# Narrower block of ones in the constant table, with the SBUF buffers around it laid out again

A Trainium2 kernel in raw Bass, reviewed for correctness before it was run.

## The reference

~~~python
import math
import jax, jax.numpy as jnp
from jax import lax
import numpy as np
D_MODEL = 1024
BATCH = 1
SEQ = 256
DEPTH = 2
CTX_LEN = 256
GRID_W = 64
W_FOURIER = D_MODEL // 2
N_FOURIER_GROUPS = 4
W_SSM = D_MODEL // 2
SSM_GROUP = 16
N_SSM_GROUPS = W_SSM // SSM_GROUP
SSM_STATE = 64
DT_MIN = 1e-3
DT_MAX = 1e-1
D_FF = ((8 * D_MODEL // 3 + 255) // 256) * 256
N_EXPERTS = 8
TOP_K = 2
D_FF_EXPERT = 7 * D_MODEL // 2
N_DENSE = (DEPTH + 1) // 2
N_MOE = DEPTH // 2
OFF_SSM = W_FOURIER
OFF_GA = W_FOURIER + W_SSM
OFF_GB = OFF_GA + D_MODEL
IN_COLS = OFF_GB + D_MODEL
EPS = 1e-6
POS_BASE = 10000.0
kernel_name = 'fourier_s5_gated_moe_diffusion_block'
def rmsnorm(x, g):
    xf = x.astype(jnp.float32)
    y = xf * lax.rsqrt(jnp.mean(xf * xf, axis=-1, keepdims=True) + EPS)
    return (y * g.astype(jnp.float32)).astype(x.dtype)
def sincos_2d(rows, dim, dtype):
    t = jnp.arange(rows * GRID_W)
    r = (t // GRID_W).astype(jnp.float32)
    col = (t % GRID_W).astype(jnp.float32)
    quarter = dim // 4
    omega = 1.0 / (POS_BASE ** (jnp.arange(quarter, dtype=jnp.float32) / quarter))
    ar = r[:, None] * omega
    ac = col[:, None] * omega
    return jnp.concatenate([jnp.sin(ar), jnp.cos(ar), jnp.sin(ac), jnp.cos(ac)], axis=-1).astype(dtype)
def adaln(cond, w_mod, b_mod):
    return jnp.split(jax.nn.silu(cond) @ w_mod + b_mod, 6, axis=-1)
def fourier_mix(u):
    b, n, _ = u.shape
    ug = u.reshape(b, n, N_FOURIER_GROUPS, W_FOURIER // N_FOURIER_GROUPS).astype(jnp.float32)
    y = jnp.fft.fft2(ug, axes=(1, 3), norm='ortho').real
    return y.reshape(b, n, W_FOURIER).astype(u.dtype)
def zoh_discretise(a_re, a_im, log_dt, b_re, b_im):
    lam = lax.complex(a_re.astype(jnp.float32), a_im.astype(jnp.float32))
    dt = jnp.exp(log_dt.astype(jnp.float32))[:, None]
    lam_dt = lam * dt
    lam_bar = jnp.exp(lam_dt)
    b_mat = lax.complex(b_re.astype(jnp.float32), b_im.astype(jnp.float32))
    b_bar = ((lam_bar - 1.0) / lam)[..., None] * b_mat
    return lam_dt, lam_bar, b_bar
def _scan_op(e1, e2):
    a1, b1 = e1
    a2, b2 = e2
    return a1 * a2, a2 * b1 + b2
def diag_scan(bu, lam_bar, lam_dt, h0):
    n = bu.shape[1]
    a = jnp.broadcast_to(lam_bar, bu.shape)
    _, h = lax.associative_scan(_scan_op, (a, bu), axis=1)
    if h0 is not None:
        steps = jnp.arange(1, n + 1, dtype=jnp.float32)[:, None, None]
        h = h + jnp.exp(lam_dt[None] * steps)[None] * h0[:, None]
    return h
def s5_branch(u_ctx, u_lat, a_re, a_im, log_dt, b_re, b_im, c_re, c_im, d_skip, need_ctx):
    dtype = u_lat.dtype
    def groups(u):
        return u.reshape(u.shape[0], u.shape[1], N_SSM_GROUPS, SSM_GROUP).astype(jnp.float32)
    uc = groups(u_ctx)
    ul = groups(u_lat)
    d = d_skip.astype(jnp.float32).reshape(N_SSM_GROUPS, SSM_GROUP)
    y_lat = d * ul
    y_ctx = d * uc
    for direction in range(2):
        rev = direction == 1
        flip = (lambda t: jnp.flip(t, axis=1)) if rev else (lambda t: t)
        lam_dt, lam_bar, b_bar = zoh_discretise(a_re[direction], a_im[direction], log_dt[direction],
                                                b_re[direction], b_im[direction])
        c_mat = lax.complex(c_re[direction].astype(jnp.float32), c_im[direction].astype(jnp.float32))
        bu_c = jnp.einsum('blgh,gph->blgp', flip(uc).astype(jnp.complex64), b_bar)
        h_c = diag_scan(bu_c, lam_bar, lam_dt, None)
        bu_l = jnp.einsum('blgh,gph->blgp', flip(ul).astype(jnp.complex64), b_bar)
        h_l = diag_scan(bu_l, lam_bar, lam_dt, h_c[:, -1])
        y_lat = y_lat + flip(jnp.einsum('blgp,ghp->blgh', h_l, c_mat).real)
        if need_ctx:
            y_ctx = y_ctx + flip(jnp.einsum('blgp,ghp->blgh', h_c, c_mat).real)
    def finish(y):
        return jax.nn.gelu(y).reshape(y.shape[0], y.shape[1], W_SSM).astype(dtype)
    return (finish(y_ctx) if need_ctx else None), finish(y_lat)
def merge_branches(p, y_s, w_four, w_glu_a, w_glu_b, w_out):
    g_a = jax.nn.sigmoid(p[..., OFF_GA:OFF_GB])
    g_b = jax.nn.sigmoid(p[..., OFF_GB:])
    y_a = fourier_mix(p[..., :OFF_SSM]) @ w_four
    y_b = (y_s @ w_glu_a) * jax.nn.sigmoid(y_s @ w_glu_b)
    return (g_a * y_a + g_b * y_b) @ w_out
def token_mixer(a_ctx, a_lat, w_in, w_four, a_re, a_im, log_dt, b_re, b_im, c_re, c_im,
                d_skip, w_glu_a, w_glu_b, w_out, need_ctx):
    p_lat = a_lat @ w_in
    if need_ctx:
        p_ctx = a_ctx @ w_in
        s_ctx = p_ctx[..., OFF_SSM:OFF_GA]
    else:
        p_ctx = None
        s_ctx = a_ctx @ w_in[:, OFF_SSM:OFF_GA]
    y_ctx, y_lat = s5_branch(s_ctx, p_lat[..., OFF_SSM:OFF_GA], a_re, a_im, log_dt,
                             b_re, b_im, c_re, c_im, d_skip, need_ctx)
    out_lat = merge_branches(p_lat, y_lat, w_four, w_glu_a, w_glu_b, w_out)
    out_ctx = merge_branches(p_ctx, y_ctx, w_four, w_glu_a, w_glu_b, w_out) if need_ctx else None
    return out_ctx, out_lat
def swiglu(t, w_gate, w_up, w_down):
    return (jax.nn.silu(t @ w_gate) * (t @ w_up)) @ w_down
def moe_swiglu(t, w_router, b_router, w_gate, w_up, w_down):
    b, n, d = t.shape
    tok = t.reshape(b * n, d)
    logits = (tok @ w_router).astype(jnp.float32) + b_router.astype(jnp.float32)
    top_v, top_i = lax.top_k(logits, TOP_K)
    top_w = jax.nn.softmax(top_v, axis=-1)
    combine = jnp.sum(jax.nn.one_hot(top_i, N_EXPERTS, dtype=jnp.float32) * top_w[..., None], axis=1)
    combine = combine.astype(tok.dtype)
    out = jnp.zeros_like(tok)
    for e in range(N_EXPERTS):
        out = out + combine[:, e:e + 1] * swiglu(tok, w_gate[e], w_up[e], w_down[e])
    return out.reshape(b, n, d)
def channel_mixer(l, t, ffn_w_gate, ffn_w_up, ffn_w_down,
                  moe_w_router, moe_b_router, moe_w_gate, moe_w_up, moe_w_down):
    i = l // 2
    if l % 2 == 0:
        return swiglu(t, ffn_w_gate[i], ffn_w_up[i], ffn_w_down[i])
    return moe_swiglu(t, moe_w_router[i], moe_b_router[i], moe_w_gate[i], moe_w_up[i], moe_w_down[i])
def setup_inputs(seed: int = 0) -> dict:
    key = jax.random.key(seed)
    ks = jax.random.split(key, 32)
    f32 = jnp.float32
    def nrm(k, shape, scale):
        return scale * jax.random.normal(k, shape, f32)
    G, P, H = N_SSM_GROUPS, SSM_STATE, SSM_GROUP
    a_im_init = math.pi * jnp.arange(P, dtype=f32)
    return {
        'x': nrm(ks[0], (BATCH, SEQ, D_MODEL), 1.0),
        'c': nrm(ks[1], (BATCH, D_MODEL), 1.0),
        'ctx': nrm(ks[2], (BATCH, CTX_LEN, D_MODEL), 1.0),
        'c_ctx': nrm(ks[3], (D_MODEL,), 1.0),
        'w_mod': nrm(ks[4], (DEPTH, D_MODEL, 6 * D_MODEL), 0.5 * D_MODEL ** -0.5),
        'b_mod': nrm(ks[5], (DEPTH, 6 * D_MODEL), 0.02),
        'norm1_g': 1.0 + nrm(ks[6], (DEPTH, D_MODEL), 0.02),
        'norm2_g': 1.0 + nrm(ks[7], (DEPTH, D_MODEL), 0.02),
        'w_in': nrm(ks[8], (DEPTH, D_MODEL, IN_COLS), D_MODEL ** -0.5),
        'w_four': nrm(ks[9], (DEPTH, W_FOURIER, D_MODEL), W_FOURIER ** -0.5),
        'ssm_a_re': -0.5 + nrm(ks[10], (DEPTH, 2, G, P), 0.01),
        'ssm_a_im': a_im_init + nrm(ks[11], (DEPTH, 2, G, P), 0.01),
        'ssm_log_dt': jax.random.uniform(ks[12], (DEPTH, 2, G), f32, math.log(DT_MIN), math.log(DT_MAX)),
        'ssm_b_re': nrm(ks[13], (DEPTH, 2, G, P, H), (2 * H) ** -0.5),
        'ssm_b_im': nrm(ks[14], (DEPTH, 2, G, P, H), (2 * H) ** -0.5),
        'ssm_c_re': nrm(ks[15], (DEPTH, 2, G, H, P), (2 * P) ** -0.5),
        'ssm_c_im': nrm(ks[16], (DEPTH, 2, G, H, P), (2 * P) ** -0.5),
        'ssm_d': nrm(ks[17], (DEPTH, W_SSM), 1.0),
        'w_glu_a': nrm(ks[18], (DEPTH, W_SSM, D_MODEL), W_SSM ** -0.5),
        'w_glu_b': nrm(ks[19], (DEPTH, W_SSM, D_MODEL), W_SSM ** -0.5),
        'w_out': nrm(ks[20], (DEPTH, D_MODEL, D_MODEL), D_MODEL ** -0.5),
        'ffn_w_gate': nrm(ks[21], (N_DENSE, D_MODEL, D_FF), D_MODEL ** -0.5),
        'ffn_w_up': nrm(ks[22], (N_DENSE, D_MODEL, D_FF), D_MODEL ** -0.5),
        'ffn_w_down': nrm(ks[23], (N_DENSE, D_FF, D_MODEL), D_FF ** -0.5),
        'moe_w_router': nrm(ks[24], (N_MOE, D_MODEL, N_EXPERTS), D_MODEL ** -0.5),
        'moe_b_router': nrm(ks[25], (N_MOE, N_EXPERTS), 0.01),
        'moe_w_gate': nrm(ks[26], (N_MOE, N_EXPERTS, D_MODEL, D_FF_EXPERT), D_MODEL ** -0.5),
        'moe_w_up': nrm(ks[27], (N_MOE, N_EXPERTS, D_MODEL, D_FF_EXPERT), D_MODEL ** -0.5),
        'moe_w_down': nrm(ks[28], (N_MOE, N_EXPERTS, D_FF_EXPERT, D_MODEL), D_FF_EXPERT ** -0.5),
        'final_g': 1.0 + nrm(ks[29], (D_MODEL,), 0.02),
    }
def reference(x, c, ctx, c_ctx, w_mod, b_mod, norm1_g, norm2_g, w_in, w_four,
              ssm_a_re, ssm_a_im, ssm_log_dt, ssm_b_re, ssm_b_im, ssm_c_re, ssm_c_im, ssm_d,
              w_glu_a, w_glu_b, w_out, ffn_w_gate, ffn_w_up, ffn_w_down,
              moe_w_router, moe_b_router, moe_w_gate, moe_w_up, moe_w_down, final_g):
    rows = x.shape[1] // GRID_W
    h = x + sincos_2d(rows, D_MODEL, x.dtype)[None]
    z = ctx
    for l in range(DEPTH):
        need_ctx = l < DEPTH - 1
        sh1, sc1, g1, sh2, sc2, g2 = [m[:, None, :] for m in adaln(c, w_mod[l], b_mod[l])]
        csh1, csc1, cg1, csh2, csc2, cg2 = adaln(c_ctx, w_mod[l], b_mod[l])
        a_lat = rmsnorm(h, norm1_g[l]) * (1.0 + sc1) + sh1
        a_ctx = rmsnorm(z, norm1_g[l]) * (1.0 + csc1) + csh1
        o_ctx, o_lat = token_mixer(a_ctx, a_lat, w_in[l], w_four[l],
                                   ssm_a_re[l], ssm_a_im[l], ssm_log_dt[l],
                                   ssm_b_re[l], ssm_b_im[l], ssm_c_re[l], ssm_c_im[l], ssm_d[l],
                                   w_glu_a[l], w_glu_b[l], w_out[l], need_ctx)
        h = h + g1 * o_lat
        f_lat = rmsnorm(h, norm2_g[l]) * (1.0 + sc2) + sh2
        h = h + g2 * channel_mixer(l, f_lat, ffn_w_gate, ffn_w_up, ffn_w_down,
                                   moe_w_router, moe_b_router, moe_w_gate, moe_w_up, moe_w_down)
        if need_ctx:
            z = z + cg1 * o_ctx
            f_ctx = rmsnorm(z, norm2_g[l]) * (1.0 + csc2) + csh2
            z = z + cg2 * channel_mixer(l, f_ctx, ffn_w_gate, ffn_w_up, ffn_w_down,
                                        moe_w_router, moe_b_router, moe_w_gate, moe_w_up, moe_w_down)
    return rmsnorm(h, final_g)
_drawn_inputs = setup_inputs
def setup_inputs(seed=0):
    import zlib
    import numpy as np
    out = dict(_drawn_inputs(seed))
    spreads = {}
    factors = {'ctx': 64.0,
     'c_ctx': 64.0,
     'norm1_g': 8.0,
     'norm2_g': 3.573,
     'ssm_a_re': 64.0,
     'ssm_a_im': 43.576,
     'ssm_log_dt': 46.744,
     'ssm_b_re': 46.864,
     'ssm_b_im': 42.56,
     'ssm_c_re': 59.64,
     'ssm_c_im': 46.112,
     'moe_b_router': 4.614,
     'final_g': 8.531}
    for name, (base, spread) in spreads.items():
        noise = np.random.default_rng([zlib.crc32(name.encode()), seed]).standard_normal(out[name].shape)
        drawn = base * np.exp(spread * noise) if base else spread * noise
        out[name] = __import__('jax').numpy.asarray(drawn.astype(out[name].dtype))
    for name, factor in factors.items():
        out[name] = (out[name] * factor).astype(out[name].dtype)
    return out
~~~

## The kernel before

This version passed the check below.

Parts that the change does not touch are left out, as marked.

~~~python
from contextlib import ExitStack
import numpy as np
import concourse.bass as bass
from concourse import mybir
F32 = mybir.dt.float32
F32R = mybir.dt.float32r
I32 = mybir.dt.int32
U32 = mybir.dt.uint32
ALU = mybir.AluOpType
ACT = mybir.ActivationFunctionType
AX = mybir.AxisListType
P = 128
D = 1024
KD = D // P
CTX = 256
SEQ = 256
NT = CTX + SEQ
DEPTH = 2
WF = 512
MB = WF // P
CHUNK = 8
NCH = NT // CHUNK
ST = 64
SG = 16
FF = 2816
FB = FF // P
PARTS = (12, 10)
NE = 8
FE = 3584
FCH = FE // 512
EPS = 1e-6
RING = 3
MRING = 3
SLOT = 4096
PLACES = KD // 2 * (SEQ // 64 + 64)
NLAG = 2 * CHUNK - 1
GW = NLAG * SG
ADA_TILES = 12 * DEPTH
MOD_BATCH = (4, 8, 12, ADA_TILES)
FFN_MOD = 12
MOD_TILE = (0, 1, 2, 3, 4, 5, 7, 10, 11, 12, 13, 14)
MOD_BEHIND = (1, 2, 3, 4, 5, 6, 7, 10, 12, 13, 14, 15)
PAIR_TILE = (2, 4, 6, 11, 13, 15)
ROWS_TILE = (4, 11, 15)
ITS = 2 * MB
NBP = 5
READ_BUF = ((3, 2, 0, 1, 3, 2, 0, 1), (4, 5, 0, 1, 4, 5, 0, 1))
TURNED = ((0, 1, 2, 4, 6), (3, 5, 7))
HALF_C = NCH // 2
C_ID, C_ONE, C_SEL, C_E16, C_MC = 0, 128, 256, 264, 280
C_FIRST = 282
C_TRI, C_IOTA, C_CS, C_CN, C_SN = 282, 410, 666, 922, 1434
C_N = 1946
def constants():
    c = np.zeros((P, C_N), np.float32)
    p = np.arange(P)
    c[:, C_ID:C_ID + P] = np.eye(P)
    c[:, C_ONE:C_ONE + P] = 1.0
    c[:, C_TRI:C_TRI + P] = p[:, None] < p[None, :]
    c[:, C_E16:C_E16 + SG] = (p[:, None] % SG) == np.arange(SG)[None, :]
    c[:, C_IOTA:C_IOTA + 256] = np.arange(256)
    a = 2 * np.pi * np.outer(p, p) / P
    s = 1.0 / np.sqrt(float(SEQ * P))
    c[:, C_CS:C_CS + P] = np.cos(a) * s
    c[:, C_CS + P:C_CS + 2 * P] = np.sin(a) * s
    t = np.arange(SEQ)
    b = 2 * np.pi * (np.outer(t, t) % SEQ) / SEQ
    c[:, C_CN:C_CN + 512] = np.cos(b).reshape(2, P, SEQ).transpose(1, 0, 2).reshape(P, 512)
    c[:, C_SN:C_SN + 512] = -np.sin(b).reshape(2, P, SEQ).transpose(1, 0, 2).reshape(P, 512)
    for j in range(2):
        c[:, C_MC + j] = p // ST == j
    c[:, C_SEL:C_SEL + 8] = (p[:, None] % 32) == np.arange(8)[None, :]
    return c
def positions():
    t = np.arange(SEQ)
    q = D // 4
    omega = (1.0 / (np.float32(10000.0) ** (np.arange(q, dtype=np.float32) / np.float32(q)))).astype(np.float32)
    ar = (t // 64).astype(np.float32)[:, None] * omega
    ac = (t % 64).astype(np.float32)[:, None] * omega
    e = np.concatenate([np.sin(ar), np.cos(ar), np.sin(ac), np.cos(ac)], axis=-1).astype(np.float32)
    e = e.T.reshape(KD, P, SEQ).transpose(1, 0, 2)
    rows, cols = e[:, 0:KD // 2, ::64].reshape(P, -1), e[:, KD // 2:KD, 0:64].reshape(P, -1)
    return np.concatenate([rows, cols], axis=1)
def program(nc, a, out, bps, cks, gds, uds, yds):
    top = ExitStack()
    with top:
        def sem(name):
            return top.enter_context(nc.semaphore(name))
        def sb(stack, name, shape, dt=F32):
            return stack.enter_context(nc.sbuf_tensor(name, shape, dt))
        ps = top.enter_context(nc.psum_tensor("ps", [P, 8, 512], F32))
        con = sb(top, "con", [P, C_N])
        hT = sb(top, "hT", [P, KD, NT])
        modv = sb(top, "modv", [P, DEPTH, 48, 2])
        bmod = sb(top, "bmod", [P, DEPTH, 48])
        gains = sb(top, "gains", [P, 5, KD])
        nsc = sb(top, "nsc", [P, 4, KD, 2])
        rms = sb(top, "rms", [P, NT])
        epst = sb(top, "epst", [P, 1])
        pick = sb(top, "pick", [P, 15])
        L8 = sb(top, "L8", [P, 3, 32])
        wrt = sb(top, "wrt", [P, KD, NE])
        brt = sb(top, "brt", [P, NE])
        dskip = sb(top, "dskip", [P, DEPTH, MB])
        mrow = sb(top, "mrow", [P, 512])
        modf = modv[:].rearrange("p l a c -> p (l a) c")
        bmodf = bmod[:].rearrange("p l a -> p (l a)")
        ident = con[:, C_ID:C_ID + P]
        ones = con[:, C_ONE:C_ONE + P]
        cond_in = sem("cond_in")
        con_in = sem("con_in")
        vectors_in = sem("vectors_in")
        inputs_in = sem("inputs_in")
        placed = sem("placed")
        table_in = sem("table_in")
        raw_in = sem("raw_in")
        ahead_in = [sem(f"ahead_in{i}") for i in range(2)]
        params_in = sem("params_in")
        landed = [sem(f"landed{i}") for i in range(RING)]
        dve_step = sem("dve_step")
        act_step = sem("act_step")
        silu_c_ready = sem("silu_c_ready")
        mod_bank_zero = sem("mod_bank_zero")
        mod_rows_done = sem("mod_rows_done")
# ... lines 125 to 264 left out
        SLOT_OF = {("w_in", 0, 0): 2, ("mod", 0, 6): 1, ("w_in", 0, 4): 1, ("mod", 0, 7): 0, ("w_in", 0, 5): 0,
# ... lines 266 to 268 left out
        FFN_SLOT = (0, 2, 1)
# ... lines 270 to 312 left out
        moe_order += [("down", FCH - 1)]
        moe_at = {k: i for i, k in enumerate(moe_order)}
        def tile_src(key):
            n, l, i = key
            if n == "mod":
                return a["w_mod"][i]
            if n in ("w_in", "w_out"):
                return a[n][l, i]
            if n in ("w_four", "w_glu_a", "w_glu_b"):
                return a[n][l]
            if n[:3] == "ffn":
                return a[n][i]
            if n == "bp":
                return bps[i]
            return cks[l * 2 + i]
        lows = ExitStack()
        aTl = sb(lows, "aTl", [P, KD, NT], F32R)
        ringl = [sb(lows, f"ringl{i}", [P, SLOT], F32R) for i in range(RING)]
        lows.close()
        early = ExitStack()
        aT = sb(early, "aT", [P, KD, NT])
        ring = [sb(early, f"ring{i}", [P, SLOT]) for i in range(RING)]
        silu_c = sb(early, "silu_c", [P, KD, 2])
        silu4 = sb(early, "silu4", [P, KD, 4, 8])
        mid = ExitStack()
        mix = ExitStack()
        zt = sb(mix, "zt", [P, CHUNK, 2, 32])
        lam1 = sb(mix, "lam1", [P, 2, 2 * 32])
        wv = sb(mix, "wv", [P, 2, 2 * 32])
        raw = sb(mix, "raw", [P, 2, 2, 32, SG])
        tmp = sb(mix, "tmp", [P, 32 * SG])
        masks = ExitStack()
        LBs = [sb(masks, f"LB{i}", [P, 4, 2, 32]) for i in range(ITS)]
        masks.close()
        later = ExitStack()
        aT2 = sb(later, "aT2", [P, KD, SEQ])
        later.close()
        mixed = ExitStack()
        Gh = sb(mixed, "Gh", [P, KD, SEQ], F32R)
        mixed.close()
        BP0 = sb(mix, "BP0", [P, 2, 4, P])
        BWs = sb(mix, "BWs", [P, 4, 2, P])
        mixed_low = ExitStack()
        Gl = sb(mixed_low, "Gl", [P, KD, NT], F32R)
        mixed_low.close()
        G = sb(mix, "G", [P, KD, NT])
        pack_lows = ExitStack()
        packl = sb(pack_lows, "packl", [P, MB, NT], F32R)
        pack_lows.close()
        pack = sb(mix, "pack", [P, MB, NT])
        out_high = ExitStack()
        OHs = sb(out_high, "OHs", [P, 2, SLOT], F32R)
# ... lines 365 to 367 left out
        OW = sb(out0_high, "OW", [P, 2, SLOT], F32R)
# ... lines 369 to 385 left out
        GR = sb(mix, "GR", [P, 2 * SLOT])
        G2 = GR[:, 0:SLOT].rearrange("p (k t) -> p k t", k=KD)
        R3 = GR[:, SLOT:2 * SLOT]
        Q = R3.rearrange("p (a m c) -> p a m c", a=4, m=4)
# ... lines 390 to 397 left out
        four_lows.close()
        uF = sb(mix, "uF", [P, MB, NT])
        prep = ExitStack()
        BPh = [sb(prep, f"BPh{i}", [P, 2, 4, P]) for i in range(NBP - 1)]
        prep.close()
        turns = ExitStack()
        BW1 = sb(turns, "BW1", [P, 4, 2, P])
        turns.close()
        reads = ExitStack()
        sb(reads, "under", [P, 1024])
        CWh = [sb(reads, f"CWh{i}", [P, 2, 4, (CHUNK + 1) * SG]) for i in range(2)]
        reads.close()
        out_high2 = ExitStack()
        OH0 = sb(out_high2, "OH0", [P, SLOT], F32R)
        out_high2.close()
        H = sb(mix, "H", [P, NCH + 1, 2, 32])
        sc1 = sb(mix, "sc1", [P, 2, 32])
        sc2 = sb(mix, "sc2", [P, 2, 32])
        cw_ = 2 * 4 * (CHUNK + 1) * SG
        blocks_third = ExitStack()
        GH4 = sb(blocks_third, "GH4", [P, D], F32R)
        sb(blocks_third, "left4", [P, cw_ - D])
        GH5 = sb(blocks_third, "GH5", [P, D], F32R)
        blocks_third.close()
        BLOCKS = [("ga", 0, m) for m in range(2, 8)] + [("f", 0, m) for m in range(4)] + [("gb", 0, m) for m in range(8)]
        BLOCK_HIGH = [GA0] + [GAs[i % 4] for i in range(9)] + [GH0, GH1, GH2, GH1, GH4, GH5, GH4, GH5]
        GATES = BLOCKS.index(("gb", 0, 0))
        work = ExitStack()
        CWs = [sb(work, f"CW{i}", [P, 2, 4, (CHUNK + 1) * SG]) for i in range(2)]
        CWs += [GR[:, SLOT - i * cw_:SLOT - i * cw_ + cw_].rearrange("p (r g c) -> p r g c", r=2, g=4) for i in (1, 2)]
        CWs += CWh
        Gs = sb(work, "Gs", [P, 2, GW])
        work.close()
        stage = sb(mix, "stage", [P, MB, NT])
        sb(mix, "behind", [P, 2 * cw_ + 2 * GW - MB * NT])
        aTh0 = sb(mix, "aTh0", [P, KD, NT], F32R)
        mix.close()
        BPs = [BP0] + BPh
        BPa = [aT[:, 2 * i:2 * i + 2, :].rearrange("p k (h g c) -> p (k h g c)", h=1, g=4)
               .rearrange("p (r g c) -> p r g c", r=2, g=4) for i in range(4)]
        def powers_buffer(l, n):
            if l == 0:
                return BPs[n % NBP][:]
            return BPa[n - 2] if 2 <= n < 6 else BP0[:]
        GLU_HIGH = ([FHs[4 + m][:] for m in range(4)] + [FHs[m][:] for m in range(4)]
                    + [aTh0[:, m, :] for m in range(4)] + [FHs[m][:] for m in range(4)])
        GLU_TILE = ("w_glu_b", "w_glu_a")
        FOUR_HIGH = [aTh0[:, 4 + m, :] for m in range(4)] + [FHs[m][:] for m in range(4)]
        def block_weights(i):
            name, _, m = BLOCKS[i]
            key = ("w_in", 0, {"ga": 2 + m // 4, "f": 0, "gb": 4 + m // 4}[name])
# ... lines 449 to 455 left out
        SQ = sb(squares, "SQ", [P, KD, NT])
# ... lines 457 to 464 left out
        FWH = [sb(ffn, "FWH0", [P, SLOT], F32R), FWH1]
        hidh1 = sb(ffn, "hidh1", [P, max(PARTS) - 8, NT], F32R)
        ffn.close()
        mid.close()
        early.close()
        moe = ExitStack()
        XGh = sb(moe, "XGh", [P, KD, 2 * P], F32R)
        XGl = sb(moe, "XGl", [P, KD, 2 * P], F32R)
        hTh = sb(moe, "hTh", [P, 2, 4, P], F32R)
        hTl = sb(moe, "hTl", [P, 2, 4, P], F32R)
        mring = [sb(moe, f"mring{i}", [P, SLOT]) for i in range(MRING)]
        WH = [sb(moe, f"WH{i}", [P, SLOT], F32R) for i in range(2)]
        WL = [sb(moe, f"WL{i}", [P, SLOT], F32R) for i in range(2)]
        ftokh = sb(moe, "ftokh", [P, 2, D], F32R)
        ftokl = sb(moe, "ftokl", [P, 2, D], F32R)
        lg = sb(moe, "lg", [P, 2, NE])
        mx = sb(moe, "mx", [P, 2, 8])
        mi = sb(moe, "mi", [P, 2, 8], U32)
        mif = sb(moe, "mif", [P, 2, 8])
        wt = sb(moe, "wt", [P, 2, 4])
        oh = sb(moe, "oh", [P, 2, 2, NE])
        sel = sb(moe, "sel", [P, 2, NE])
        comb = sb(moe, "comb", [P, 2, NE + 2])
        rank = sb(moe, "rank", [P, 2, NE + 2])
        cnt = sb(moe, "cnt", [P, 1])
        cnti = sb(moe, "cnti", [P, 1], I32)
        S = sb(moe, "S", [P, 2, 2 * P], F32R)
        wtok = sb(moe, "wtok", [P, 2, 2])
        SelT = sb(moe, "SelT", [P, 2, SEQ], F32R)
        wslot = sb(moe, "wslot", [P, 2])
        gs = sb(moe, "gs", [P, 2, 512])
        hd = sb(moe, "hd", [P, 2, 512])
        yeh = sb(moe, "yeh", [P, D], F32R)
        yel = sb(moe, "yel", [P, D], F32R)
        moe.close()
        tail = ExitStack()
        fin = sb(tail, "fin", [P, KD, SEQ])[:]
        tail.close()
        mlanded = [sem(f"mlanded{i}") for i in range(MRING)]
        down_done = sem("down_done")
        logits_done = sem("logits_done")
        weights_exp = sem("weights_exp")
        top_ready = sem("top_ready")
        sel_ready = sem("sel_ready")
        rank_done = sem("rank_done")
        rank_ready = sem("rank_ready")
        count_ready = sem("count_ready")
        ftok_done = sem("ftok_done")
        ftok_high = sem("ftok_high")
# ... lines 514 to 532 left out
        first_half = sem("first_half")
        block = top.enter_context(nc.Block())
        shared = [("S", j) for j in range(4)] + [("T", c) for c in range(5)] + [("W", 0), ("T", 5)]
        misc_order = ([(0,) + m_ for m_ in shared] + [(0, "T", 6)] + [(1,) + m_ for m_ in shared]
                      + [(1, "G", 0), (1, "G", 1), (1, "T", 6), (1, "G", 2), (1, "G", 3)])
        MISC = len(misc_order)
        FIRST = 5
        FTOK_BANK = (0, 1, 2, 4)
        TILES = len(moe_order)
        HALF = SLOT // 2
# ... lines 543 to 572 left out
        def _(sp):
            sp.dma_start(silu_c[:], a["cT"]).then_inc(cond_in, 16)
            sp.dma_start(con[:, 0:C_FIRST], a["con"][:, 0:C_FIRST]).then_inc(con_in, 16)
            def ring_load(key):
                n = stream_at[key]
# ... lines 578 to 580 left out
                if n == RING:
                    for i, key_ in enumerate((("mod", 0, 3), ("w_in", 0, 1))):
                        sp.dma_start(GR[:, SLOT * i:SLOT * i + SLOT], tile_src(key_)).then_inc(ahead_in[i], 16)
                    sp.dma_start(raw[:].rearrange("p a r c h -> p (a r c h)"), a["bc"][0]).then_inc(raw_in, 16)
                    sp.dma_start(con[:, C_FIRST:C_N], a["con"][:, C_FIRST:C_N]).then_inc(inputs_in, 16)
                    for t, name in ((dskip, "dskip"), (wrt, "wrt"), (brt, "brt")):
                        sp.dma_start(t[:], a[name]).then_inc(inputs_in, 16)
# ... lines 588 to 671 left out
            for q in range(4):
                sp.wait_ge(out_ready, 2 * q + 2)
                sp.dma_start(out[:, 2 * q:2 * q + 2, :], fin[:, 2 * q:2 * q + 2, :]).then_inc(out_stored, 16)
            sp.wait_ge(out_stored, 16 * 4)
        @block.scalar
        def _(act):
# ... lines 678 to 701 left out
            def masked(l, n):
# ... lines 703 to 711 left out
                for c in range(2):
                    nc.scalar.activation(LBs[n][:].rearrange("p g r (c h) -> p c r g h", c=2)[:, c],
                                         raw[:, 0, :, c0:c0 + 4, :], ACT.Copy,
                                         scale=con[:, C_MC + c:C_MC + c + 1]).then_inc(b_masked, 1)
            def turned(l, n):
                mh, q = n // 4, n % 4
                b = 0 if n in TURNED[0] else 1
                BW = (BWs, BW1)[b]
# ... lines 720 to 1030 left out
            def take_weights(pas, i, par, to):
                b, _, u = misc_use(pas, i, ("W", 0), par)
                act.wait_ge(misc_done, u + 1)
                nc.scalar.activation(wslot[:, to:to + 1], ps[:, 6 + b, SEQ:SEQ + 1], ACT.Copy)
                nc.scalar.activation(SelT[:, to, :], ps[:, 6 + b, 0:SEQ], ACT.Copy).then_inc(misc_taken[b], 1)
            def xg_high(g):
                return XGh[:, 2 * g:2 * g + 2, :].rearrange("p a c -> p (a c)")
# ... lines 1038 to 1096 left out
            for m in range(KD):
                act.wait_ge(last_added, m + 1)
                nc.scalar.activation(fin[:, m, :], hT[:, m, CTX:NT], ACT.Square).then_inc(last_squared, 1)
            act.wait_ge(last_sums, 1)
            nc.scalar.activation(rms[0:ST, 0:P], ps[0:ST, 4, 0:P], ACT.Sqrt, scale=1.0 / D,
                                 bias=epst[0:ST, 0:1]).then_inc(root_ready, 1)
        @block.vector
        def _(dve):
            V = nc.vector
# ... lines 1106 to 1118 left out
            BIG = 12582912.0
# ... lines 1120 to 1423 left out
            def hidden_low(m, m0):
                dve.wait_ge(hid_high, m + 1)
                V.tensor_tensor(hidl[:, m - m0, :], hid[:, m - m0, :],
                                hidh(m - m0).bitcast(F32), ALU.subtract).then_inc(hid_low, 1)
            def residual(key, l, m, gate, lo, squares=True):
                bank, free = arrived(dve, key)
                for s_ in range(lo // CTX, 2):
# ... lines 1431 to 1462 left out
            for l in range(DEPTH):
# ... lines 1464 to 1508 left out
                UN = 8
                sb0 = scans[0]
                def scan(lo, hi):
                    with dve.Fori(lo, hi) as i:
                        for u in range(UN):
                            now = H[:, bass.ds(i * UN + (HALF_C * l + u), 1), :, :].rearrange("p o r c -> p (o r) c")
                            nxt = H[:, bass.ds(i * UN + (HALF_C * l + u + 1), 1), :, :].rearrange("p o r c -> p (o r) c")
                            if u:
                                dve.wait_ge(scan_step, sb0 + i * (4 * UN) + 4 * u)
                            V.tensor_tensor(sc1[:], now, l8r, ALU.mult).then_inc(scan_step, 1)
                            V.tensor_tensor(sc2[:, ::-1, :], now, l8x, ALU.mult).then_inc(scan_step, 1)
                            dve.wait_ge(scan_step, sb0 + i * (4 * UN) + 4 * u + 1)
                            V.tensor_tensor(sc1[:], sc1[:], nxt, ALU.add).then_inc(scan_step, 1)
                            dve.wait_ge(scan_step, sb0 + i * (4 * UN) + 4 * u + 3)
                            V.tensor_tensor(nxt, sc1[:], sc2[:], ALU.add).then_inc(scan_step, 1)
                        dve.wait_ge(scan_step, sb0 + i * (4 * UN) + 4 * UN)
                if l == 0:
# ... lines 1526 to 1653 left out
            for t in range(2):
                for j in range(2):
                    link(V.tensor_scalar(oh[:, t, j, :], iota[:, 0:NE], mif[:, t, j:j + 1], None, ALU.is_equal))
            V.tensor_tensor(sel[:], oh[:, :, 0, :], oh[:, :, 1, :], ALU.add).then_inc(sel_ready, 1)
            dve.wait_ge(sel_ready, 1)
            V.tensor_tensor(wt[:, :, 0:1], mx[:, :, 1:2], mx[:, :, 0:1], ALU.subtract).then_inc(top_ready, 1)
# ... lines 1660 to 1666 left out
            features_low(1, 2)
            dve.wait_ge(rank_done, 1)
            link(V.tensor_tensor(rank[:, :, 0:NE], rank[:, :, 0:NE], ps[:, 7, 16:32].rearrange("p (a e) -> p a e", a=2), ALU.add))
            link(V.reduce_max(cnt[:], ps[:, 7, 32:40], AX.X))
# ... lines 1671 to 1775 left out
            dve.wait_ge(count_ready, 1)
            most = dve.value_load(cnti[0:1, 0:1], min_val=0, max_val=SEQ)
            pairs_of(dve, 0, lambda i: pair(0, i))
            with dve.If(most > P):
# ... lines 1780 to 1794 left out
            for m in range(KD):
                V.scalar_tensor_tensor(fin[:, m, :], hT[:, m, CTX:NT], gains[:, 4, m:m + 1], ps[:, 5, 0:SEQ],
                                       ALU.mult, ALU.mult).then_inc(out_ready, 1)
        @block.tensor
        def _(pe):
            mm = nc.tensor.matmul
            def mod_sums(t):
# ... lines 1802 to 1810 left out
                for k in range(KD):
                    g = 32 * (k % 4)
                    last = mm(ps[g:g + 8, 2, :], silu4[:, k, t % 4, :], wv[:, k, :],
                              start=(t % 4 == 0 and k < 4), stop=(t % 4 == 3 and k >= 4), skip_group_check=True)
                last.then_inc(mod_rows_done, 1)
            def mod_pair(t):
                pe.wait_ge(mod_step, 2 * KD * (t - FFN_MOD + 1))
                pe.wait_ge(mod_rows_taken, t // 4)
                for i in (t - 1, t):
                    for v in range(2):
                        g, r = 32 * (2 * (i % 2) + v), 2 * (i % 4) + v
                        last = mm(ps[g:g + 8, 2, :], pick[:, 7 - r:15 - r], acc[:, i % 2, v, :],
                                  start=(i % 4 < 2), stop=(i % 4 >= 2), skip_group_check=True)
                last.then_inc(mod_rows_done, 2)
            def mod_turn(t):
# ... lines 1826 to 1831 left out
                for q in range(4):
                    last = mm(cols[:, q], mrow[:, P * q:P * q + P],
                              con[:, C_SEL:C_SEL + 8].rearrange("p (t c) -> p t c", c=2), start=True, stop=True)
                last.then_inc(mod_cols_done, 1)
            def turn(l, n):
                b = powers_buffer(l, n)
                pe.wait_ge(powers_made, ITS * l + n + 1)
                for r in range(2):
                    bank = bank_for(pe, ("turn", l, n, r))
                    for g in range(4):
                        last = nc.tensor.transpose(bank[:, P * g:P * g + P], b[:, r, g, :], ident)
                    last.then_inc(side_done, 1)
            def lags(l, n):
# ... lines 1845 to 1851 left out
                for r in range(2):
                    for g in range(4):
                        rows = slice(32 * g, 32 * g + 32)
                        last = mm(bank[rows, o:o + P], LBs[n][:, g, r, :], CWs[b][:, r, g, s_:s_ + P],
                                  start=(q == 0 and r == 0), stop=(q == 3 and r == 1), skip_group_check=True)
                last.then_inc(lags_done, 1)
            pe.wait_ge(silu_c_ready, 1)
# ... lines 1859 to 1922 left out
                    mm(bank, wh[:, k, :], aTh0[:, 4 + k, :], start=(k == 0), stop=False)
                for k in range(MB):
                    pe.wait_ge(glu_rest, k + 1)
                    mm(bank, wh[:, k, :], packl[:, k, :], start=False, stop=False)
                pe.wait_ge(glu_w_low, i + 1)
                for k in range(MB):
                    last = mm(bank, wl[:, k, P * m:P * m + P], aTh0[:, 4 + k, :], start=False, stop=(k == MB - 1))
                last.then_inc(dense_done, 1)
            def sums(l, n):
                g0 = 2 if (l, n) == (1, 1) else 0
                bank = bank_for(pe, ("ss", l, n))
                for k in range(KD):
                    pe.wait_ge(sq_ready, KD * (2 * l + n) + k + 1)
                    for g in range(g0, 4):
                        x = SQ if (l, n) == (0, 1) else aT
                        last = mm(bank[32 * g:32 * g + 32, 0:P], ones[:, 0:32], x[:, k, P * g:P * g + P],
                                  start=(k == 0), stop=(k == KD - 1))
                last.then_inc(dense_done, 1)
            def inverse_rows(l, n):
                g0 = 2 if (l, n) == (1, 1) else 0
                rows = slice(32 * g0, P)
                bank = bank_for(pe, ("inv", l, n))
                pe.wait_ge(inv_ready, 2 * l + n + 1)
                for g in range(g0, 4):
                    last = mm(bank[:, P * g:P * g + P], ident[rows, 32 * g:32 * g + 1].to_broadcast([P - 32 * g0, P]),
                              rms[rows, 0:P], start=True, stop=True)
                last.then_inc(dense_done, 1)
            def keep_on(bank, n):
                for _ in range(n):
                    mm(bank[:, 0:256], ident, con[:, 0:256], start=True, stop=True)
            for t in range(2):
                mod_sums(t)
            pe.wait_ge(con_in, 16)
            sums(0, 0)
            mod_sums(2)
            idle_bank = bank_for(pe, ("u", 0, 0))
            keep_on(idle_bank, 8)
            mod_sums(3)
            keep_on(idle_bank, 1)
            mod_turn(3)
            inverse_rows(0, 0)
            keep_on(idle_bank, 5)
            def split_outputs():
                banks = [bank_for(pe, ("out", 1, m)) for m in range(8)]
                highs = [v.rearrange("p (k c) -> p k c", k=KD) for v in (OH0[:], OHs[:, 1, :])]
                lows_ = [ringl[slot_at[stream_at[out_tiles[h]]]][:].rearrange("p (k c) -> p k c", k=KD) for h in range(2)]
                for h in range(2):
                    pe.wait_ge(w_high, len(split_tiles) + h + 1)
                    for k in range(KD):
                        pe.wait_ge(mixed_high, KD + k + 1)
                        for m in range(4):
                            mm(banks[4 * h + m][:, 0:SEQ], highs[h][:, k, P * m:P * m + P], Gh[:, k, :],
                               start=(k == 0), stop=False)
                for h in range(2):
                    pe.wait_ge(w_low, len(split_tiles) + h + 1)
                    for m in range(4):
                        for k in range(KD):
                            mm(banks[4 * h + m][:, 0:SEQ], lows_[h][:, k, P * m:P * m + P], Gh[:, k, :],
                               start=False, stop=False)
                        for k in range(KD):
                            pe.wait_ge(mixed_rest, KD + k + 1)
                            last = mm(banks[4 * h + m][:, 0:SEQ], highs[h][:, k, P * m:P * m + P], Gl[:, k, CTX:NT],
                                      start=False, stop=(k == KD - 1))
                        last.then_inc(dense_done, 1)
# ... lines 1987 to 2079 left out
            for l in range(DEPTH):
# ... lines 2081 to 2111 left out
                def first_transform():
                    pe.wait_ge(inputs_in, 4 * 16)
                    for m in range(4):
                        taken(pe, ("f", l, m))
                        for t in range(2 * l, 4):
                            product(("dft1", l, m, t), [(uF[:, m, P * t:P * t + P], con[:, C_CS:C_CS + 256])], 256)
                def second_transform():
                    for m in range(4):
# ... lines 2120 to 2135 left out
                for m in range(4):
# ... lines 2137 to 2139 left out
                    for d in range(2):
                        bank = bank_for(pe, ("E", l, m, d))
                        for g in range(4):
                            for r in range(2):
                                o = (2 * g + r) * NCH
                                for c in range(2):
# ... lines 2146 to 2148 left out
                                    if d:
                                        u_ = u_.rearrange("p (s c) -> p s c", s=2)[:, :, ::-1]
                                        o_ = o_.rearrange("p (s c) -> p s c", s=2)
                                    last = mm(o_, w[:, d, g, r, rows], u_, start=True, stop=True)
                        last.then_inc(side_done, 1)
                if l == 0:
# ... lines 2155 to 2183 left out
                for mh in range(2):
# ... lines 2185 to 2189 left out
                    for i in range(8):
                        m, g = 2 * mh + i // 4, i % 4
                        for d in range(2):
                            for r in range(2):
                                for c in range(2):
# ... lines 2195 to 2200 left out
                                    mm(o_, w[rows, i // 4, d, r, g, :], h_, start=((i, d, r) == (0, 0, 0)),
                                       stop=False, skip_group_check=True)
                    if mh == 0:
                        pe.wait_ge(toep_in, 16 * CHUNK * (l + 1))
                    for i in range(8):
                        m, g = 2 * mh + i // 4, i % 4
                        for c in range(2):
                            q = 8 * m + 2 * g + c
                            last = mm(banks[c][:, NCH * i:NCH * i + NCH], R3[:, P * q:P * q + P],
                                      pack4[:, m, 2 * g + c, :], start=False, stop=(i == 7), skip_group_check=True)
                            if i == 7:
                                last.then_inc(side_done, 1)
# ... lines 2213 to 2288 left out
            for k in range(KD):
                pe.wait_ge(a_ready, (2 * DEPTH - 1) * KD + k + 1)
                for t in range(2):
                    last = mm(ps[:, 7 - t, 0:NE], aT[:, k, CTX + P * t:CTX + P * t + P], wrt[:, k, :],
                              start=(k == 0), stop=(k == KD - 1))
                if k == KD - 1:
                    last.then_inc(logits_done, 1)
                for t in range(2):
                    last = nc.tensor.transpose(ps[:, FTOK_BANK[2 * t + k // 4], P * (k % 4):P * (k % 4) + P],
                                               aT[:, k, CTX + P * t:CTX + P * t + P], ident)
                    if k % 4 == 3:
                        last.then_inc(ftok_done, 1)
            keep_on(idle_bank, 5)
            pe.wait_ge(sel_ready, 1)
            tri = con[:, C_TRI:C_TRI + P]
            mm(ps[:, 7, 16:24], tri, sel[:, 0, :], start=True, stop=True)
            mm(ps[:, 7, 24:32], ones, sel[:, 0, :], start=True, stop=False)
            mm(ps[:, 7, 24:32], tri, sel[:, 1, :], start=False, stop=True)
            mm(ps[:, 7, 32:40], ones, sel[:, 0, :], start=True, stop=False)
            mm(ps[:, 7, 32:40], ones, sel[:, 1, :], start=False, stop=True).then_inc(rank_done, 1)
            keep_on(idle_bank, 3)
            pe.wait_ge(ftok_low, 2)
            def misc(pas, i, what, par=0):
                b, n, _ = misc_use(pas, i, what, par)
                if not (pas == 0 and i == "before" and what in (("G", 0), ("G", 1))):
                    pe.wait_ge(misc_taken[b], n)
                return ps[:, 6 + b, :]
            def gather(pas, i, g, par=0):
                bank = misc(pas, i, ("G", g), par)
                for k in range(2):
                    o = P * (2 * g + k)
                    for n, (f, t) in enumerate(((ftokh, 0), (ftokl, 0), (ftokh, 1), (ftokl, 1))):
                        last = mm(bank[:, 2 * P * k:2 * P * k + 2 * P], f[:, t, o:o + P], S[:, t, :],
                                  start=(n == 0), stop=(n == 3))
                last.then_inc(misc_done, 1)
            def turn_weights(pas, i, par, of):
                bank = misc(pas, i, ("W", 0), par)
                for t in range(2):
                    nc.tensor.transpose(bank[:, P * t:P * t + P], S[:, t, P * of:P * of + P].bitcast(F32), ident)
                for t in range(2):
                    last = mm(bank[:, SEQ:SEQ + 1], S[:, t, P * of:P * of + P].bitcast(F32), wtok[:, t, of:of + 1],
                              start=(t == 0), stop=(t == 1))
                last.then_inc(misc_done, 1)
            def turn_hidden(pas, i, x, c, par):
                bank = misc(pas, i, ("T", c), par)
                pe.wait_ge(hid_ready, x * FCH + c + 1)
                for j in range(4):
                    last = nc.tensor.transpose(bank[:, P * j:P * j + P], hd[:, c % 2, P * j:P * j + P], ident)
                last.then_inc(misc_done, 1)
            def scatter(pas, i, j, par, of):
                bank = misc(pas, i, ("S", j), par)
                for i_ in range(2):
                    m = 2 * j + i_
                    for y, part in enumerate((yeh, yel)):
                        last = mm(bank[:, 256 * i_:256 * i_ + 256], part[:, P * m:P * m + P], SelT[:, of, :],
                                  start=(y == 0), stop=(y == 1))
                last.then_inc(misc_done, 1)
# ... lines 2346 to 2367 left out
            def pair(pas, i):
                for par in range(2):
# ... lines 2370 to 2372 left out
                    for t, (kind, c) in enumerate(moe_order):
# ... lines 2374 to 2381 left out
                        else:
                            outs = [(ps[:, 2 * (c % 2) + (kind == "up"), :],
                                     [((XGh[:, k, P * par:P * par + P], XGl[:, k, P * par:P * par + P]), 512 * k)
                                      for k in range(KD)], True, True)]
                            if kind == "gate" and c >= 2:
                                pe.wait_ge(hid_ready, x * FCH + c - 1)
# ... lines 2388 to 2436 left out
            pe.wait_ge(count_ready, 1)
            most = pe.value_load(cnti[0:1, 0:1], min_val=0, max_val=SEQ)
            gathered(0, "before", 0)
            pairs_of(pe, 0, lambda i: pair(0, i))
            with pe.If(most > P):
                begin(1)
                gathered(1, "before", 0)
                pairs_of(pe, 1, lambda i: pair(1, i))
                pe.wait_ge(ye_low, 4 * NE)
            for j in range(4):
                pe.wait_ge(ye_low, 2 * NE - 1 + j // 2)
                for i_ in range(2):
                    m = 2 * j + i_
                    for y, part in enumerate((yeh, yel)):
                        last = mm(ps[:, j, 256 * i_:256 * i_ + 256], part[:, P * m:P * m + P], SelT[:, 1, :],
                                  start=(y == 0), stop=(y == 1))
                last.then_inc(last_done, 1)
            for k in range(KD):
                pe.wait_ge(last_squared, k + 1)
                for g in range(2):
                    last = mm(ps[32 * g:32 * g + 32, 4, 0:P], ones[:, 0:32], fin[:, k, P * g:P * g + P],
                              start=(k == 0), stop=(k == KD - 1))
            last.then_inc(last_sums, 1)
            pe.wait_ge(last_inverse, 1)
            for g in range(2):
                last = mm(ps[:, 5, P * g:P * g + P], ident[0:ST, 32 * g:32 * g + 1].to_broadcast([ST, P]),
                          rms[0:ST, 0:P], start=True, stop=True)
            last.then_inc(last_spread, 1)
def layout(x, c, ctx, c_ctx, w_mod, b_mod, norm1_g, norm2_g, w_in, w_four, ssm_a_re, ssm_a_im, ssm_log_dt,
           ssm_b_re, ssm_b_im, ssm_c_re, ssm_c_im, ssm_d, w_glu_a, w_glu_b, w_out, ffn_w_gate, ffn_w_up,
           ffn_w_down, moe_w_router, moe_b_router, moe_w_gate, moe_w_up, moe_w_down, final_g):
    def cut(w, rows, cols):
        lead = w.shape[:-2]
        k, n = w.shape[-2:]
        w = w.reshape(*lead, k // P, P, n // cols, cols)
        nl = len(lead)
        w = w.transpose(*range(nl), nl + 2, nl + 1, nl, nl + 3)
        return w.reshape(*lead, n // cols, P, (k // P) * cols)
    def vec(v):
        v = v.reshape(*v.shape[:-1], v.shape[-1] // P, P)
        return np.moveaxis(v, -1, 0)
    r = {"con": constants(), "pos": positions()}
    tok = np.concatenate([ctx[0], x[0]], axis=0)
    r["xT"] = tok.T.reshape(KD, P, NT).transpose(1, 0, 2)
# ... lines 2481 to 2510 left out
def declare(nc, arrays):
    a = {k: nc.dram_tensor("in_" + k, v.shape, F32, kind="ExternalInput").ap() for k, v in arrays.items()}
    out = nc.dram_tensor("out", (P, KD, SEQ), F32, kind="ExternalOutput").ap()
    bps = nc.dram_tensor("bps", (2, P, SLOT), F32, kind="Internal").ap()
    cks = nc.dram_tensor("cks", (2 * DEPTH, P, SLOT), F32, kind="Internal").ap()
    gds = nc.dram_tensor("gds", (DEPTH, MB, P, GW), F32, kind="Internal").ap()
    uds = nc.dram_tensor("uds", (DEPTH, MB, P, NT), F32, kind="Internal").ap()
    yds = nc.dram_tensor("yds", (DEPTH, MB, P, NT), F32, kind="Internal").ap()
    program(nc, a, out, bps, cks, gds, uds, yds)
def kernel(**inputs):
# ... lines 2521 to 2526 left out
    y = r.results[0]["out"]
    return np.ascontiguousarray(y.transpose(1, 0, 2).reshape(D, SEQ).T)[None]
~~~

## The change

The table of constants keeps 32 columns of ones instead of 128. The three router matmuls that need a 128-wide block of ones read one column broadcast, and the PE keep-busy matmuls read the identity twice instead of running on into the ones. The space saved takes `sc1` and `silu_c` into the permanent region, and two small pads bring `aT`, the weight ring, `aTh0` and the MoE buffers to round addresses. In the MoE phase the wide float32r tensors `S`, `SelT`, `yeh` and `yel` are placed ahead of the small routing tensors.

~~~diff
--- before.py
+++ after.py
@@ -46,17 +46,17 @@
 NBP = 5
 READ_BUF = ((3, 2, 0, 1, 3, 2, 0, 1), (4, 5, 0, 1, 4, 5, 0, 1))
 TURNED = ((0, 1, 2, 4, 6), (3, 5, 7))
 HALF_C = NCH // 2
-C_ID, C_ONE, C_SEL, C_E16, C_MC = 0, 128, 256, 264, 280
-C_FIRST = 282
-C_TRI, C_IOTA, C_CS, C_CN, C_SN = 282, 410, 666, 922, 1434
-C_N = 1946
+C_ID, C_ONE, C_SEL, C_E16, C_MC = 0, 128, 160, 168, 184
+C_FIRST = 186
+C_TRI, C_IOTA, C_CS, C_CN, C_SN = 186, 314, 570, 826, 1338
+C_N = 1850
 def constants():
     c = np.zeros((P, C_N), np.float32)
     p = np.arange(P)
     c[:, C_ID:C_ID + P] = np.eye(P)
-    c[:, C_ONE:C_ONE + P] = 1.0
+    c[:, C_ONE:C_ONE + 32] = 1.0
     c[:, C_TRI:C_TRI + P] = p[:, None] < p[None, :]
     c[:, C_E16:C_E16 + SG] = (p[:, None] % SG) == np.arange(SG)[None, :]
     c[:, C_IOTA:C_IOTA + 256] = np.arange(256)
     a = 2 * np.pi * np.outer(p, p) / P
@@ -105,9 +105,9 @@
         mrow = sb(top, "mrow", [P, 512])
         modf = modv[:].rearrange("p l a c -> p (l a) c")
         bmodf = bmod[:].rearrange("p l a -> p (l a)")
         ident = con[:, C_ID:C_ID + P]
-        ones = con[:, C_ONE:C_ONE + P]
+        ones = con[:, C_ONE:C_ONE + 32]
         cond_in = sem("cond_in")
         con_in = sem("con_in")
         vectors_in = sem("vectors_in")
         inputs_in = sem("inputs_in")
@@ -324,16 +324,18 @@
                 return a[n][i]
             if n == "bp":
                 return bps[i]
             return cks[l * 2 + i]
+        sc1 = sb(top, "sc1", [P, 2, 32])
+        silu_c = sb(top, "silu_c", [P, KD, 2])
+        sb(top, "to_phase", [P, 32])
         lows = ExitStack()
         aTl = sb(lows, "aTl", [P, KD, NT], F32R)
         ringl = [sb(lows, f"ringl{i}", [P, SLOT], F32R) for i in range(RING)]
         lows.close()
         early = ExitStack()
         aT = sb(early, "aT", [P, KD, NT])
         ring = [sb(early, f"ring{i}", [P, SLOT]) for i in range(RING)]
-        silu_c = sb(early, "silu_c", [P, KD, 2])
         silu4 = sb(early, "silu4", [P, KD, 4, 8])
         mid = ExitStack()
         mix = ExitStack()
         zt = sb(mix, "zt", [P, CHUNK, 2, 32])
@@ -410,9 +412,8 @@
         out_high2 = ExitStack()
         OH0 = sb(out_high2, "OH0", [P, SLOT], F32R)
         out_high2.close()
         H = sb(mix, "H", [P, NCH + 1, 2, 32])
-        sc1 = sb(mix, "sc1", [P, 2, 32])
         sc2 = sb(mix, "sc2", [P, 2, 32])
         cw_ = 2 * 4 * (CHUNK + 1) * SG
         blocks_third = ExitStack()
         GH4 = sb(blocks_third, "GH4", [P, D], F32R)
@@ -429,8 +430,9 @@
         Gs = sb(work, "Gs", [P, 2, GW])
         work.close()
         stage = sb(mix, "stage", [P, MB, NT])
         sb(mix, "behind", [P, 2 * cw_ + 2 * GW - MB * NT])
+        sb(mix, "to_phase_too", [P, 32])
         aTh0 = sb(mix, "aTh0", [P, KD, NT], F32R)
         mix.close()
         BPs = [BP0] + BPh
         BPa = [aT[:, 2 * i:2 * i + 2, :].rearrange("p k (h g c) -> p (k h g c)", h=1, g=4)
@@ -476,8 +478,12 @@
         WH = [sb(moe, f"WH{i}", [P, SLOT], F32R) for i in range(2)]
         WL = [sb(moe, f"WL{i}", [P, SLOT], F32R) for i in range(2)]
         ftokh = sb(moe, "ftokh", [P, 2, D], F32R)
         ftokl = sb(moe, "ftokl", [P, 2, D], F32R)
+        S = sb(moe, "S", [P, 2, 2 * P], F32R)
+        SelT = sb(moe, "SelT", [P, 2, SEQ], F32R)
+        yeh = sb(moe, "yeh", [P, D], F32R)
+        yel = sb(moe, "yel", [P, D], F32R)
         lg = sb(moe, "lg", [P, 2, NE])
         mx = sb(moe, "mx", [P, 2, 8])
         mi = sb(moe, "mi", [P, 2, 8], U32)
         mif = sb(moe, "mif", [P, 2, 8])
@@ -487,16 +493,12 @@
         comb = sb(moe, "comb", [P, 2, NE + 2])
         rank = sb(moe, "rank", [P, 2, NE + 2])
         cnt = sb(moe, "cnt", [P, 1])
         cnti = sb(moe, "cnti", [P, 1], I32)
-        S = sb(moe, "S", [P, 2, 2 * P], F32R)
         wtok = sb(moe, "wtok", [P, 2, 2])
-        SelT = sb(moe, "SelT", [P, 2, SEQ], F32R)
         wslot = sb(moe, "wslot", [P, 2])
         gs = sb(moe, "gs", [P, 2, 512])
         hd = sb(moe, "hd", [P, 2, 512])
-        yeh = sb(moe, "yeh", [P, D], F32R)
-        yel = sb(moe, "yel", [P, D], F32R)
         moe.close()
         tail = ExitStack()
         fin = sb(tail, "fin", [P, KD, SEQ])[:]
         tail.close()
@@ -1934,9 +1936,9 @@
                 for k in range(KD):
                     pe.wait_ge(sq_ready, KD * (2 * l + n) + k + 1)
                     for g in range(g0, 4):
                         x = SQ if (l, n) == (0, 1) else aT
-                        last = mm(bank[32 * g:32 * g + 32, 0:P], ones[:, 0:32], x[:, k, P * g:P * g + P],
+                        last = mm(bank[32 * g:32 * g + 32, 0:P], ones, x[:, k, P * g:P * g + P],
                                   start=(k == 0), stop=(k == KD - 1))
                 last.then_inc(dense_done, 1)
             def inverse_rows(l, n):
                 g0 = 2 if (l, n) == (1, 1) else 0
@@ -1948,9 +1950,9 @@
                               rms[rows, 0:P], start=True, stop=True)
                 last.then_inc(dense_done, 1)
             def keep_on(bank, n):
                 for _ in range(n):
-                    mm(bank[:, 0:256], ident, con[:, 0:256], start=True, stop=True)
+                    mm(bank[:, 0:256], ident, ident.unsqueeze(1).to_broadcast([P, 2, P]), start=True, stop=True)
             for t in range(2):
                 mod_sums(t)
             pe.wait_ge(con_in, 16)
             sums(0, 0)
@@ -2301,12 +2303,12 @@
             keep_on(idle_bank, 5)
             pe.wait_ge(sel_ready, 1)
             tri = con[:, C_TRI:C_TRI + P]
             mm(ps[:, 7, 16:24], tri, sel[:, 0, :], start=True, stop=True)
-            mm(ps[:, 7, 24:32], ones, sel[:, 0, :], start=True, stop=False)
+            mm(ps[:, 7, 24:32], ones[:, 0:1].to_broadcast([P, P]), sel[:, 0, :], start=True, stop=False)
             mm(ps[:, 7, 24:32], tri, sel[:, 1, :], start=False, stop=True)
-            mm(ps[:, 7, 32:40], ones, sel[:, 0, :], start=True, stop=False)
-            mm(ps[:, 7, 32:40], ones, sel[:, 1, :], start=False, stop=True).then_inc(rank_done, 1)
+            mm(ps[:, 7, 32:40], ones[:, 0:1].to_broadcast([P, P]), sel[:, 0, :], start=True, stop=False)
+            mm(ps[:, 7, 32:40], ones[:, 0:1].to_broadcast([P, P]), sel[:, 1, :], start=False, stop=True).then_inc(rank_done, 1)
             keep_on(idle_bank, 3)
             pe.wait_ge(ftok_low, 2)
             def misc(pas, i, what, par=0):
                 b, n, _ = misc_use(pas, i, what, par)
@@ -2453,9 +2455,9 @@
                 last.then_inc(last_done, 1)
             for k in range(KD):
                 pe.wait_ge(last_squared, k + 1)
                 for g in range(2):
-                    last = mm(ps[32 * g:32 * g + 32, 4, 0:P], ones[:, 0:32], fin[:, k, P * g:P * g + P],
+                    last = mm(ps[32 * g:32 * g + 32, 4, 0:P], ones, fin[:, k, P * g:P * g + P],
                               start=(k == 0), stop=(k == KD - 1))
             last.then_inc(last_sums, 1)
             pe.wait_ge(last_inverse, 1)
             for g in range(2):
~~~

## The check

The check is the build for the chip, then a run in the instruction-level simulator with its race detector on. The run must end, and the outputs must be finite and agree with the reference within bounds. The ways it can end:

A. it passes
B. a data race: two accesses to the same memory (SBUF, PSUM or DRAM) that nothing orders, a PSUM bank conflict among them
C. a semaphore race: a wait that different increments can meet, or an increment or clear that is not ordered with a wait and can change what the wait sees
D. deadlock or hang: instructions wait on each other for ever, whether the build finds the cycle, the simulator stops, or the run times out
E. NaN or inf turns up in an output or on the way
F. wrong values: finite, but they differ from the reference by more than the check allows
G. a read of memory that was never written or still holds another tile's data, or an access out of bounds
H. the build refuses the kernel: no space, an operand or instruction that the hardware rules do not allow, or a check of the builder such as low-precision accumulation
I. the chip stops the program with an error

## The review, before the run

**Constant table.** The new offsets tile without gaps: ID 0–128, ONE 128–160, SEL 160–168, E16 168–184, MC 184–186, TRI 186–314, IOTA 314–570, CS 570–826, CN 826–1338, SN 1338–1850. `C_FIRST` = 186 still splits the two loads after MC. `con_in` therefore covers ident, ones, SEL, E16 and MC, and TRI onwards waits on `inputs_in` as before. The old `con[:, 0:256]` in `keep_on` would now reach columns 186–255, which belong to the second DMA. The change replaces it with ident read twice, so that hazard is closed.

**Uses of `ones`.** `sums` and the final norm wrote `ones[:, 0:32]` and now write `ones`, which is the same operand. The three router matmuls use `ones[:, 0:1].to_broadcast([P, P])` as stationary operand. `inverse_rows` already does this with a column of `ident`, so the form builds, and the values are exact. A 128-wide use in an omitted line would be missed, but none is visible.

**`keep_on` operand.** The moving operand is now `[P, 2, P]` with a zero step, against an output `bank[:, 0:256]`. Element counts agree, 256 and 256. Elsewhere ranks are matched: `con[:, C_SEL:C_SEL + 8].rearrange("p (t c) -> p t c", c=2)` and the reversed `u_`/`o_` pair. If the builder compares shapes and not sizes, it refuses here. The bank and its ordering do not change.

**Address arithmetic** (floats, each tensor rounded up to 32 bytes, taking no further tensors in the omitted lines).
- The top region was 7664 and becomes 7664 − 96 + 64 + 16 + 32 = 7680.
- `aT` and `ring` move up 16. `silu_c` leaves `early`, so `silu4` stays at 24064 and `mix` stays at 24320.
- In `mix`, everything after `H` moves down 64, and `aTh0` moves from offset 28832 to 28800.
- The peak falls by 32 floats, so space is not at risk.

**MoE against `mix`.** The MoE base moves 16 against `mix`, so prefetch into reused memory is the main race candidate. In `mix` offsets:
- `mring[2]` now ends at 1792, exactly the end of `raw[:, 0]`. It ended at 1776, already inside the last slice that `masked` reads.
- `WH[0]` ends at 5888, the end of row 0 of `G`/`Gl`; it was 5872.
- `WH[1]` ends at 9984, the end of `pack` row 0; it was 9968.
- `WL[0]` and `WL[1]` end at `GR` columns 2560 and 6656; they were 2544 and 6640.

No buffer reaches a row or half that it did not touch before, so the existing waits cover the same accesses. `mring` against `ring`, and `XGh` and `fin` against `aT`, keep their relative places.

**Reordered MoE tensors.** `S`, `SelT`, `yeh` and `yel` now lie over `H` (offsets 22272–25344). `lg` through `wslot` follow, and `gs` and `hd` end near 27600, below `aTh0`. The writes of `S`, `SelT`, `yeh` and `yel` come after the layer 1 norm and routing, following `logits_done` or later PE increments. By then the PE has finished with `OH0` and the read-outs.

**FFN and squares overlays.** These are laid out from the unchanged base 24320. The visible sizes are multiples of 512. Moving `stage` (25984–28032) down 64 puts no new row under a boundary at a multiple of 512 or 256. An FFN region ending between 28800 and 28832 would now touch `aTh0`; sizes in multiples of 512 make 28672 the largest possible end below it.

**`sc1` and `silu_c`.** They are private memory now. `sc1` is written before it is read in each scan step, under unchanged `scan_step` waits. `silu_c` still comes from the first DMA. The pads are never read. `GH4`/`GH5` still lie over `CW0`/`CW1`, since all moved together.

**Semaphores.** No increment or wait changes, and the number of matmuls and the placement of `then_inc` are the same.

**Least trust:** the rank mismatch in `keep_on`, then the overlays in the omitted lines.

Chances: A 77%, B 7%, C 1%, D 1%, E 1%, F 2%, G 3%, H 7%, I 1%.

Forecast: A.

## The result

The version passed the check. It also gave the right result on a Trainium2 chip.

## An earlier try

An earlier version of this change read memory that it had not written, or went out of bounds:

~~~text
RuntimeError: Attempt to read data for sbuf tensor con (id: 6) accessed memory that's partially uninitialized
~~~

From that version to this one:

~~~diff
--- before.py
+++ after.py
@@ -1945,19 +1945,19 @@
                 rows = slice(32 * g0, P)
                 bank = bank_for(pe, ("inv", l, n))
                 pe.wait_ge(inv_ready, 2 * l + n + 1)
                 for g in range(g0, 4):
                     last = mm(bank[:, P * g:P * g + P], ident[rows, 32 * g:32 * g + 1].to_broadcast([P - 32 * g0, P]),
                               rms[rows, 0:P], start=True, stop=True)
                 last.then_inc(dense_done, 1)
             def keep_on(bank, n):
                 for _ in range(n):
-                    mm(bank[:, 0:256], ident, con[:, 0:256], start=True, stop=True)
+                    mm(bank[:, 0:256], ident, ident.unsqueeze(1).to_broadcast([P, 2, P]), start=True, stop=True)
             for t in range(2):
                 mod_sums(t)
             pe.wait_ge(con_in, 16)
             sums(0, 0)
             mod_sums(2)
             idle_bank = bank_for(pe, ("u", 0, 0))
             keep_on(idle_bank, 8)
             mod_sums(3)
             keep_on(idle_bank, 1)
~~~

## Which parts matter

Each of these was run through the same check:

- the change without its part at lines 50 to 58 (from `C_ID, C_ONE, C_SEL, C_E16, C_MC = 0, 128, 256, 264, 280`) of the kernel before: was refused by the build ("AssertionError: ran out of SBUF while allocating tensor aTh0 (dt.float32r[128, 8, 512]); need 16384B, have 16224B (base=213120, top=229344) /   line 2527, in kernel: declare(nc, arrays) /   line 2521, in declare: program(nc, a, out, bps, cks, gds, uds, yds)")
- the change without its part at lines 1952 to 2457 (from `mm(bank[:, 0:256], ident, con[:, 0:256], start=True, stop=True)`) of the kernel before: was refused by the build ("AssertionError: matmul output partition dimension mismatch: expected 32 (lhsT free dimension), but got 128 /   line 2527, in kernel: declare(nc, arrays) /   line 2521, in declare: program(nc, a, out, bps, cks, gds, uds, yds)")

## Why

**The split load of `con`.** The table arrives in two transfers: `con[:, 0:C_FIRST]` counts on `con_in`, and `con[:, C_FIRST:C_N]` counts on `inputs_in`. With `C_FIRST` cut from 282 to 186, the first transfer carries ident, the ones, SEL, E16 and MC.

The PE waits `pe.wait_ge(con_in, 16)` and then runs `keep_on(idle_bank, 8)`. In the lines shown it waits for `inputs_in` only later, in `first_transform`. So early `keep_on` calls may read only columns 0 to 185.

The old operand `con[:, 0:256]` lay inside the 282 columns of the old first transfer. After the cut it would take in columns 186 to 255, which is 70 columns that no passed wait covers.

The earlier try decides this. It failed with `Attempt to read data for sbuf tensor con (id: 6) accessed memory that's partially uninitialized`, and the only difference from the passing version is that line of `keep_on`. The new operand `ident.unsqueeze(1).to_broadcast([P, 2, P])` reads columns 0 to 127 twice. It still gives 256 columns for `bank[:, 0:256]`.

**The width of the ones.** A stationary operand 32 columns wide gives 32 output partitions. That suits `sums` and the final norm, whose outputs are `bank[32 * g:32 * g + 32, 0:P]` and `ps[32 * g:32 * g + 32, 4, 0:P]`.

The router counts need 128 output partitions. `ones[:, 0:1].to_broadcast([P, P])` supplies them, and each output partition still sums `sel` over all 128 tokens with weight 1. The run with the parts at 1952 to 2457 put back was refused with `expected 32 (lhsT free dimension), but got 128`. A router line left at plain `ones` is therefore a build error and not a wrong count.

**Space.** Without the narrower table the build stopped at `aTh0`: `need 16384B, have 16224B`, which is 160 bytes short. The table shrinks by 96 floats, or 384 bytes, after rounding to 32 bytes. That leaves 224 bytes beyond `aTh0` in the passing version.

The moves and the pad `to_phase` take 112 floats in the top region, and 80 floats are freed again when `silu_c` and `sc1` leave their old places. They add 32 floats behind `behind`. The narrow table is what pays for them.

**Offsets inside the table.** The new names tile without gaps up to 1850, and every use shown goes through the names. After the change no use shown has a bare column range over `con`.

**Memory shared between phases.** The MoE buffers up to `ftokl` move 16 floats against the `mix` buffers up to `H`. By the visible sizes, `WH[0]` now ends exactly at the end of row 0 of `G`, and `WH[1]` at the end of row 0 of `pack`. `S`, `SelT`, `yeh` and `yel` now lie over `H`. `sc1` and `silu_c` stop sharing memory. The race detector found nothing in the full run.

**What is not settled.** Several waits that order the MoE loads against earlier readers are in lines left out, so their cover is known only from the clean run. The base in the refusal, 213120, is 256 bytes above the sum of the visible tensors (212864). That may be a reserve or tensors in lines left out, so absolute addresses are not pinned. Leaving out either pad, the moves of `sc1` and `silu_c`, or the MoE reordering was not run.

## On a chip

This version also gave the right result on a Trainium2 chip, so correctness is not left open for the inputs used there. Whether the repeated-identity operand keeps the PE clock released as the old one did, and whether the new addresses change the speed, rests on nothing shown; the Trainium skill's page "TensorE: Matmul & The Clock Gate" says that the clock follows recent PE activity.

## The review in hindsight

The forecast was right. The deciding step was to compare the old operand with the new load boundary: "The old `con[:, 0:256]` in `keep_on` would now reach columns 186–255, which belong to the second DMA." The earlier try failed on a partly unwritten read of `con` and was cured by that one line.

Some places were weaker than they could have been. "A 128-wide use in an omitted line would be missed" left a risk open without asking what a 32-wide stationary operand does. It yields 32 output partitions, so a use writing 128 partitions does not match its output, and the refused run shows the builder catching exactly that.

The rank mismatch in `keep_on`, named as least trust, was an open question about the builder. The build accepted a `[P, 2, P]` moving operand against a 256-column output.

The statement "space is not at risk" was sound, because the peak falls below that of a version that built. The margin was not counted, though; the refused run puts it at 224 bytes.

The ordering of the reordered MoE tensors was given as "following `logits_done` or later PE increments" with no line quoted. The run found no race there, but the text did not prove the ordering.

## What to carry to other kernels

When a table is loaded in parts and its layout shrinks, look for every bare column range over it and check each against the new boundary and the wait that precedes it. Filler work whose result is thrown away still reads memory, and the earlier try failed there. When a shared constant operand is narrowed, check each use by the width it must give the output: a narrow stationary operand against a full output is refused by the build, and where all its columns are equal, as with ones, a broadcast column restores the width. When a saving pays for pads and moved buffers, count the bytes to the top of SBUF, since here the layout did not fit without the saving.
